# A change to a kernel

A Trainium2 kernel in Tile for eight cores. Each change is traced through the code before it is run; then its result is given, and at the end why.

## The inputs

From the reference program:

~~~python
D_MODEL = 2048
BATCH = 1
SEQ = 256
DEPTH = 1
CHUNK = 64
N_LEFT_CHUNKS = 8
BAND = (N_LEFT_CHUNKS + 1) * CHUNK
ATT_WIDTH = D_MODEL // 2
ATT_HEADS = 8
ATT_HEAD_DIM = ATT_WIDTH // ATT_HEADS
MAX_REL = 128
REL_SIZE = 2 * MAX_REL + 1
GRN_WIDTH = D_MODEL - ATT_WIDTH
GRN_HEADS = 8
GRN_KEY_DIM = GRN_WIDTH // GRN_HEADS
GRN_VAL_DIM = GRN_WIDTH // GRN_HEADS
MIX_WIDTH = ATT_WIDTH + GRN_WIDTH
IN_COLS = 3 * ATT_WIDTH + 4 * GRN_WIDTH
D_FF = -(-8 * D_MODEL // (3 * 256)) * 256
EPS = 1e-6
kernel_name = "hybrid_chunk_attn_hgrn2_block"
_drawn_inputs = setup_float32
def setup_float32(seed: int = 0) -> dict:
    key = jax.random.key(0)
    ks = jax.random.split(key, 16)
    f32 = jnp.float32
    x = jax.random.normal(ks[0], (BATCH, SEQ, D_MODEL), f32)
    norm1_gain = 1.0 + 0.02 * jax.random.normal(ks[1], (DEPTH, D_MODEL), f32)
    w_in = jax.random.normal(ks[2], (DEPTH, D_MODEL, IN_COLS), f32) * D_MODEL ** -0.5
    rel_bias = 0.1 * jax.random.normal(ks[3], (DEPTH, ATT_HEADS, REL_SIZE), f32)
    lower_bounds = 0.1 * jax.random.normal(ks[4], (DEPTH + 1, GRN_WIDTH), f32)
    grn_norm_gain = 1.0 + 0.02 * jax.random.normal(ks[5], (DEPTH, GRN_VAL_DIM), f32)
    attn_out_gain = 1.0 + 0.02 * jax.random.normal(ks[6], (DEPTH, ATT_WIDTH), f32)
    w_out = jax.random.normal(ks[7], (DEPTH, MIX_WIDTH, D_MODEL), f32) * MIX_WIDTH ** -0.5
    norm2_gain = 1.0 + 0.02 * jax.random.normal(ks[8], (DEPTH, D_MODEL), f32)
    w_gate = jax.random.normal(ks[9], (DEPTH, D_MODEL, D_FF), f32) * D_MODEL ** -0.5
    w_up = jax.random.normal(ks[10], (DEPTH, D_MODEL, D_FF), f32) * D_MODEL ** -0.5
    w_down = jax.random.normal(ks[11], (DEPTH, D_FF, D_MODEL), f32) * D_FF ** -0.5
    final_gain = 1.0 + 0.02 * jax.random.normal(ks[12], (D_MODEL,), f32)
    return {"x": x, "norm1_gain": norm1_gain, "w_in": w_in, "rel_bias": rel_bias,
            "lower_bounds": lower_bounds, "grn_norm_gain": grn_norm_gain,
            "attn_out_gain": attn_out_gain, "w_out": w_out, "norm2_gain": norm2_gain,
            "w_gate": w_gate, "w_up": w_up, "w_down": w_down, "final_gain": final_gain}
def setup_float32(seed=0):
    import zlib
    import numpy as np
    out = dict(_drawn_inputs(seed))
    spreads = {}
    factors = {'lower_bounds': 8.0,
     'grn_norm_gain': 6.814,
     'attn_out_gain': 4.566,
     'norm2_gain': 4.718,
     'final_gain': 2.903}
    for name, (base, spread) in spreads.items():
        noise = np.random.default_rng([zlib.crc32(name.encode()), seed]).standard_normal(out[name].shape)
        drawn = base * np.exp(spread * noise) if base else spread * noise
        out[name] = __import__('jax').numpy.asarray(drawn.astype(out[name].dtype))
    for name, factor in factors.items():
        out[name] = (out[name] * factor).astype(out[name].dtype)
    return out
def setup_inputs():
    return {k: jnp.asarray(v).astype(jnp.bfloat16) for k, v in setup_float32(0).items()}
~~~

## The kernel

This version passes the check below.

~~~python
import concourse.bass as bass
from concourse import mybir
BF = mybir.dt.bfloat16
F32 = mybir.dt.float32
U8 = mybir.dt.uint8
ACT = mybir.ActivationFunctionType
ALU = mybir.AluOpType
AXX = mybir.AxisListType.X
EPS = 1e-6
G8 = [list(range(8))]
A8 = ("core_a", "core_b", "hbm")
SCALE = 128 ** -0.5
SYNC = mybir.DependencyInfo(mybir.DependencyClass.Sync, mybir.DependencyReason.DATA)
def input_shard_spec():
    return {
        "rel_bias": (None, A8, None),
        "lower_bounds": (None, A8),
        "attn_out_gain": (None, A8),
        "w_out": (None, None, A8),
        "norm2_gain": (None, A8),
        "w_gate": (None, None, A8),
        "w_up": (None, None, A8),
        "w_down": (None, None, A8),
        "final_gain": (A8,),
    }
def kernel(tc, ins, outs):
    nc = tc.nc
    with tc.sbuf_pool(name="sb", bufs=1) as sb:
        with tc.manual_schedule():
            _body(tc, nc, ins, outs, sb)
def _body(tc, nc, ins, outs, sb):
    early = tc.psum_pool(name="ps", bufs=8)
    pp = early.__enter__()
    def bank(dt=F32):
        return pp.tile([128, 512 if dt == F32 else 1024], dt, name="bank", tag="bank")
    def T(name, shape, dt=BF, tag=None):
        return sb.tile(shape, dt, name=name, **({"tag": tag} if tag else {}))
    V, A, P, PE, SP = nc.vector, nc.scalar, nc.gpsimd, nc.tensor, nc.sync
    wm = T("wm", [128, 512])
    V.memset(wm[:].bitcast(F32), 0.0)
    def warm(n):
        wb = bank()
        for _ in range(n):
            PE.matmul(wb[:], lhsT=wm[:, 0:128], rhs=wm[:], start=True, stop=True)
    warm(5)
    inflight = []
    def load(out, in_, depth=4, after=(), eng=SP):
        i_ = eng.dma_start(out=out, in_=in_).ins
        deps = [d for d in after]
        if depth and len(inflight) >= depth:
            deps.append(inflight[-depth])
        for d in deps:
            tc.add_manual_dep(i_, d.name, SYNC, reason="load pacing")
        inflight.append(i_)
        return i_
    x = ins["x"][0]
    xs = T("xs", [128, 2, 2048])
    xsf = xs[:].rearrange("p h c -> p (h c)")
    xv = x.rearrange("(h p) c -> p h c", p=128)
    for c in range(4):
        load(xs[:, :, c * 512:(c + 1) * 512], xv[:, :, c * 512:(c + 1) * 512], depth=0)
    pid = SP.partition_id()
    par = pid % 2
    pr = pid // 2
    wv = ins["w_in"][0].rearrange("(k p) c -> p k c", p=128)
    winb = T("winb", [128, 3, 16, 256])
    win = [winb[:, r] for r in range(3)]
    wg_own = T("wgown", [128, 16, 128])
    tbase = [4096 - par * 1024, par * 1024, 5120 - par * 3072]
    qoff = [((pr + 3 - r) % 4) * 256 for r in range(3)]
    col = [SP.snap(tbase[r] + qoff[r]) for r in range(3)]
    gcol = SP.snap(pid * 128 + 6144)
    owncol = SP.snap(pid * 256)
    def load_win(r, k0, k1, **kw):
        load(win[r][:, k0:k1, :], wv[:, k0:k1, bass.ds(col[r], 256)], **kw)
    A.preload_act_table_set("natural_log_exp_and_others")
    g1r = T("g1r", [16, 128])
    A.dma_start(out=g1r[:], in_=ins["norm1_gain"][0].rearrange("(k p) -> k p", p=128))
    apid = A.partition_id()
    acol = A.snap((4096 - (apid % 2) * 1024) + ((apid // 2 + 3) % 4) * 256)
    for c in range(4):
        load(win[0][:, 4 * c:4 * c + 4, :], wv[:, 4 * c:4 * c + 4, bass.ds(acol, 256)], depth=0, eng=A)
    identf = T("identf", [128, 128], F32)
    P.memset(identf[:], 0.0)
    P.affine_select(out=identf[:], in_=identf[:], compare_op=ALU.not_equal, fill=1.0, base=0,
                    pattern=[[-1, 128]], channel_multiplier=1)
    ident = T("ident", [128, 128])
    V.tensor_copy(ident[:], identf[:])
    rext = nc.dram_tensor("rext", [512], BF)
    rb = ins["rel_bias"][0]
    P.dma_start(out=rext[0:257].rearrange("(o c) -> o c", o=1), in_=rb[0:1, 0:257])
    P.dma_start(out=rext[257:512].rearrange("(c o) -> c o", o=1), in_=rb[0:1, 256:257].broadcast_to([255, 1]))
    lbr = T("lbr", [128, 2])
    P.dma_start(out=lbr[:], in_=ins["lower_bounds"].rearrange("r p -> p r"))
    gn = T("gn", [128, 1])
    P.dma_start(out=gn[:], in_=ins["grn_norm_gain"].rearrange("o p -> p o"))
    ag = T("ag", [128, 1])
    P.dma_start(out=ag[:], in_=ins["attn_out_gain"].rearrange("o p -> p o"))
    g2 = T("g2", [128, 2])
    P.dma_start(out=g2[:], in_=ins["norm2_gain"][0].rearrange("(b p) -> p b", p=128))
    fg = T("fg", [128, 256])
    P.dma_start(out=fg[:], in_=ins["final_gain"][:].rearrange("(o c) -> o c", o=1).broadcast_to([128, 256]))
    anti = T("anti", [128, 128])
    P.memset(anti[:], 0.0)
    P.affine_select(out=anti[:], in_=anti[:], compare_op=ALU.not_equal, fill=1.0, base=-127,
                    pattern=[[1, 128]], channel_multiplier=1)
    cmf = T("cmf", [128, 128], F32)
    P.memset(cmf[:], 1.0)
    P.affine_select(out=cmf[:], in_=cmf[:], compare_op=ALU.is_ge, fill=0.0, base=0,
                    pattern=[[1, 128]], channel_multiplier=-1)
    ones = T("ones", [128, 128])
    V.memset(ones[:], 1.0)
    ones8 = T("ones8", [8, 128], F32)
    V.memset(ones8[:], 1.0)
    epsb = T("epsb", [128, 1], F32)
    V.memset(epsb[:], EPS)
    g1p = bank(BF)
    PE.transpose(g1p[:, 0:16], g1r[:], ident[0:16, 0:16])
    g1 = T("g1", [128, 16], F32)
    V.tensor_copy(g1[:], g1p[:, 0:16])
    sndb = T("sndb", [128, 3, 8, 256])
    rcvb = T("rcvb", [128, 3072], F32)
    snd = [sndb[:, 0], sndb[:, 0], sndb[:, 1]]
    rcv2 = [rcvb[:, 1024 * r:1024 * r + 1024].bitcast(BF).rearrange("p (s t) -> p s t", s=8) for r in range(2)]
    rcv = [rcv2[0], rcv2[0], rcv2[1]]
    for r in (0, 2):
        P.memset(snd[r].rearrange("p s t -> p (s t)").bitcast(F32), 0.0)
    hk = T("hk", [128, 2, 128])
    for b in range(2):
        src = rext[1 + 128 * b:1 + 128 * b + 128]
        P.dma_start(out=hk[:, b, :], in_=bass.AP(tensor=src.tensor, offset=src.offset, ap=[[1, 128], [1, 128]]))
    def rsqrt_mean(out, in_, n, tmp):
        p = out.shape[0]
        A.activation(tmp, in_, ACT.Ln, bias=epsb[0:p, :], scale=1.0 / n)
        A.activation(out, tmp, ACT.Exp, scale=-0.5)
    vpid = V.partition_id()
    vpr = vpid // 2
    vq = [V.snap(((vpr + 3 - r) % 4) * 2) for r in range(3)]
    ppid = P.partition_id()
    pp1 = P.snap(((ppid // 2 + 2) % 4) * 2)
    vp = [V.snap(((vpr + r + 1) % 4) * 2) for r in range(3)]
    xt = T("xt", [128, 16, 256])
    xo = T("xo", [128, 2, 2, 128], F32)
    junk = xo[:, 0].rearrange("p b t -> p (b t)").bitcast(BF)
    loc = [None] + [T(f"loc{r}", [128, 2, 256]) for r in (1, 2)]
    mx = [T(f"mx{h}", [128, 2, 128]) for h in range(2)]
    mall = [T(f"mall{h}", [128, 8, 2, 128]) for h in range(2)]
    sa = [T(f"sa{h}", [1, 128], F32) for h in range(2)]
    saall = [T(f"saall{h}", [8, 128], F32) for h in range(2)]
    x2g = [T(f"x2g{h}", [128, 2, 128]) for h in range(2)]
    h2b = T("h2b", [128, 2, 8, 2, 128])
    h2 = [h2b[:, h] for h in range(2)]
    sx = [T(f"sx{h}", [1, 128], F32) for h in range(2)]
    sxall = [T(f"sxall{h}", [8, 128], F32) for h in range(2)]
    sndf = sndb[:].rearrange("p r s t -> p (r s t)")
    ff = [sndf[:, 768 * h:768 * h + 768].rearrange("p (n t) -> p n t", n=6) for h in range(2)]
    gsb, slb, usb = [sndf[:, 1536 * i:1536 * i + 1536].bitcast(F32).rearrange("p (n t) -> p n t", n=6)
                     for i in (1, 2, 3)]
    fall = [T(f"fall{h}", [128, 8, 5, 128]) for h in range(2)]
    fall5 = [mall[0][0:64, 4 * h:4 * h + 4].rearrange("p r s t -> p (r s t)").rearrange("p (r t) -> p r t", r=8)
             for h in range(2)]
    fin = [T(f"fin{h}", [128, 129], F32) for h in range(2)]
    finall = [rcvb[:, 1032 * h:1032 * h + 1032].rearrange("p (r c) -> p r c", r=8) for h in range(2)]
    wo = T("wo", [128, 16, 256])
    wov = ins["w_out"][0].rearrange("(k p) c -> p k c", p=128)
    wgu = T("wgu", [128, 16, 2, 704])
    gv = ins["w_gate"][0].rearrange("(k p) c -> p k c", p=128)
    uv = ins["w_up"][0].rearrange("(k p) c -> p k c", p=128)
    wl = xsf[:, 0:2048].rearrange("p (k c) -> p k c", k=16)
    wd = winb[:].rearrange("p r k c -> p (r k c)").rearrange("p (r b c) -> p r b c", r=8, b=6)
    dv = ins["w_down"][0].rearrange("(r q) c -> r q c", q=704)
    def load_gu(c0, c1, **kw):
        for c in range(c0, c1):
            load(wgu[:, 2 * c:2 * c + 2, 0, :], gv[:, 2 * c:2 * c + 2, :], **kw)
            load(wgu[:, 2 * c:2 * c + 2, 1, :], uv[:, 2 * c:2 * c + 2, :])
    shared = [t[:] for t in [rcvb] + mall + saall + [h2b] + sxall + fall]
    with tc.collective(replica_groups=G8, shared_outs=shared, sems=17) as cc:
        sems = list(cc.sems)
        def send(dst, src, pattern="R p f -> S p R f", a2a=False):
            s = sems.pop(0)
            kw = {"rearrange": pattern} if a2a else {"repeat": pattern}
            inc = cc.remote_dma_broadcast_einops(dst, src, remote_sem=s, **kw)
            return (s, inc, dst)
        def recv(tok):
            cc.wait_inc(tok[0], tok[1], acquire=[tok[2]])
        ss1 = T("ss1", [128, 2, 4], F32)
        pj = [None] * 3
        def proj(r, k0, k1):
            if k0 == 0:
                pj[r] = bank()
            for k in range(k0, k1):
                for b in range(2):
                    PE.matmul(pj[r][:, b * 256:(b + 1) * 256], lhsT=win[r][:, k, b * 128:(b + 1) * 128],
                              rhs=xt[:, k, :], start=(k == 0 and b == 0), stop=(k == 15), skip_group_check=True)
        for c in range(4):
            pt = bank(BF)
            ptv = pt[:].rearrange("p (k h t) -> p k h t", k=4, h=2)
            for k in range(4):
                for h in range(2):
                    cc_ = (4 * c + k) * 128
                    PE.transpose(ptv[:, k, h, :], xs[:, h, cc_:cc_ + 128], ident[:])
            V.tensor_tensor(xt[:, 4 * c:4 * c + 3, :], pt[:, 0:768].rearrange("p (k t) -> p k t", k=3),
                            g1[:, 4 * c:4 * c + 3].unsqueeze(2).broadcast_to([128, 3, 256]), op=ALU.mult)
            A.activation(xt[:, 4 * c + 3, :], pt[:, 768:1024], ACT.Copy, scale=g1[:, 4 * c + 3:4 * c + 4])
            for h in range(2):
                A.activation(junk, xs[:, h, c * 512:(c + 1) * 512], ACT.Square, accum_out=ss1[:, h, c:c + 1])
        proj(0, 0, 16)
        def evac(r):
            src = pj[r][:].rearrange("p (b t) -> p b t", b=2)
            return V.tensor_copy(snd[r][:, bass.ds(vq[r], 2), :], src)
        for r in (1, 2):
            for c in range(4):
                load_win(r, 4 * c, 4 * c + 4)
        evac(0)
        s1 = T("s1", [128, 2], F32)
        V.tensor_reduce(s1[:], ss1[:], axis=AXX, op=ALU.add)
        rs1 = T("rs1", [128, 2], F32)
        s1t = T("s1t", [128, 2], F32)
        rsqrt_mean(rs1[:], s1[:], 2048, s1t[:])
        mq = T("mq", [1, 128])
        V.memset(mq[:], 0.0)
        V.memset(mq[:, 0:64], 1.0)
        mk = T("mk", [1, 128])
        V.memset(mk[:], 0.0)
        V.memset(mk[:, 64:128], -1e30)
        cm = T("cm", [128, 256], U8)
        for h in range(2):
            V.tensor_copy(cm[:, 128 * h:128 * h + 128], cmf[:])
            V.memset(cm[0:64, 128 * h + 64:128 * h + 128], 0)
        cmask = T("cmask", [128, 256], F32)
        V.memset(cmask[:], 1.0)
        for c in range(4):
            V.memset(cmask[:, 64 * c:64 * c + 1], 0.0)
        at = T("at", [128, 2, 128])
        V.memset(at[:], 0.0)
        lbe = T("lbe", [128, 4], F32)
        V.tensor_tensor(lbe[:, 0:1], lbr[:, 1:2], lbr[:, 0:1], op=ALU.subtract)
        A.activation(lbe[:, 0:1], lbe[:, 0:1], ACT.Exp)
        V.tensor_scalar(lbe[:, 0:1], lbe[:, 0:1], 1.0, None, op0=ALU.add)
        V.reciprocal(lbe[:, 1:2], lbe[:, 0:1])
        V.tensor_scalar(lbe[:, 2:3], lbe[:, 1:2], -1.0, 1.0, op0=ALU.mult, op1=ALU.add)
        gnf = T("gnf", [128, 1], F32)
        V.tensor_copy(gnf[:], gn[:])
        agf = T("agf", [128, 1], F32)
        V.tensor_copy(agf[:], ag[:])
        g2f = T("g2f", [128, 2], F32)
        V.tensor_copy(g2f[:], g2[:])
        proj(1, 0, 8)
        proj(1, 8, 16)
        rbp = bank()
        for h in range(2):
            PE.matmul(rbp[:, h * 128:(h + 1) * 128], lhsT=rs1[:, h:h + 1].broadcast_to([128, 128]),
                      rhs=identf[:], start=True, stop=True)
        rbc = T("rbc", [128, 256], F32)
        A.copy(rbc[:], rbp[:, 0:256])
        rbq = T("rbq", [128, 256], F32)
        P.tensor_scalar(rbq[:], rbc[:], SCALE, None, op0=ALU.mult)
        e1 = evac(1)
        a0 = send(rcv[0], snd[0], "R p S f -> S p R f", a2a=True)
        load_wg = lambda c, **kw: load(wg_own[:, 4 * c:4 * c + 4, :], wv[:, 4 * c:4 * c + 4, bass.ds(gcol, 128)], **kw)
        xown_s = T("xown_s", [128, 2, 256])
        for c in range(4):
            load_wg(c, after=[e1.ins] if c == 0 else [])
        load(xown_s[:], xv[:, :, bass.ds(owncol, 256)])
        proj(2, 0, 16)
        f32t = lambda i: xsf[:, 512 * i:512 * i + 512].bitcast(F32)
        fs, ft, kt, lf, qs, enb, qf = [f32t(i) for i in range(7)]
        recv(a0)
        fq, qr = [sndf[:, 4096 + 1024 * i:5120 + 1024 * i].bitcast(F32).rearrange("p (s t) -> p s t", s=2) for i in range(2)]
        rb2 = rbc[:].unsqueeze(1).broadcast_to([128, 2, 256])
        V.tensor_tensor(qr, rcv[0][:, bass.ds(vp[0], 2), :], rb2, op=ALU.mult)
        V.tensor_scalar(fq, qr, -40.0, None, op0=ALU.max)
        e2 = evac(2)
        for i, b_ in enumerate((rbq, rbc)):
            P.tensor_tensor(loc[1][:, i, :], rcv[1][:, bass.ds(pp1 + i, 1), :].rearrange("p o t -> p (o t)"), b_[:], op=ALU.mult)
        a2 = send(rcv[2], snd[2], "R p S f -> S p R f", a2a=True)
        qa, ka = loc[1][:, 0, :], loc[1][:, 1, :]
        A.activation(fs, fq[:, 0, :], ACT.Exp, scale=-1.0)
        A.activation(fs, fs, ACT.Ln, bias=1.0)
        A.activation(fs, fs, ACT.Exp, scale=-1.0)
        V.tensor_scalar(ft, fs, lbe[:, 2:3], lbe[:, 1:2], op0=ALU.mult, op1=ALU.add)
        A.activation(qs, fq[:, 1, :], ACT.Exp, scale=-1.0)
        A.activation(lf, ft, ACT.Ln)
        A.activation(qs, qs, ACT.Ln, bias=1.0)
        A.activation(qs, qs, ACT.Exp, scale=-1.0)
        P.tensor_scalar(kt, ft, -1.0, 1.0, op0=ALU.mult, op1=ALU.add)
        P.tensor_tensor(qf, qr[:, 1, :], qs, op=ALU.mult)
        for c in (2, 3, 0, 1):
            load(wo[:, 4 * c:4 * c + 4, :], wov[:, 4 * c:4 * c + 4, :], after=[e2.ins] if c == 2 else [])
        load(wgu[:, 0:2, 0, :], gv[:, 0:2, :])
        pp2 = PE.snap(((PE.partition_id() // 2 + 3) % 4) * 2)
        scs, nms = [], []
        for h in range(2):
            sc = bank()
            for kb in range(h + 1):
                o = sc[:, kb * 128:(kb + 1) * 128]
                PE.matmul(o, lhsT=qa[:, h * 128:(h + 1) * 128], rhs=ka[:, kb * 128:(kb + 1) * 128],
                          start=True, stop=False)
                PE.matmul(o, lhsT=hk[:, h - kb, :], rhs=anti[:], start=False, stop=(kb != h))
                if kb == h:
                    PE.matmul(o, lhsT=mq[:], rhs=mk[:], start=False, stop=True)
            nm = T(f"nm{h}", [128, 1], F32)
            V.tensor_reduce(nm[:], sc[:, 0:128 * (h + 1)], axis=AXX, op=ALU.max, negate=True)
            scs.append(sc)
            nms.append(nm)
        gp = bank()
        for k in range(16):
            PE.matmul(gp[:, 0:256], lhsT=wg_own[:, k, :], rhs=xt[:, k, :], start=(k == 0), stop=(k == 15))
        pe_, rsum, rinv, pbs, pts = [], [], [], [], []
        for h in range(2):
            nk = 128 * (h + 1)
            pe_.append(T(f"pe{h}", [128, nk], F32))
            rsum.append(T(f"rsum{h}", [128, 1], F32))
            rinv.append(T(f"rinv{h}", [128, 1], F32))
            pbs.append(T(f"pb{h}", [128, nk]))
            pts.append(T(f"pt{h}", [128, nk]))
        def softexp(h):
            A.activation(pe_[h][:], scs[h][:, 0:128 * (h + 1)], ACT.Exp, bias=nms[h][:], accum_out=rsum[h][:])
        def softnorm(h):
            V.reciprocal(rinv[h][:], rsum[h][:])
            V.tensor_scalar(pbs[h][:], pe_[h][:], rinv[h][:], None, op0=ALU.mult)
        def soft_t(h):
            ptp = bank(BF)
            for kb in range(h + 1):
                PE.transpose(ptp[:, kb * 128:(kb + 1) * 128], pbs[h][:, kb * 128:(kb + 1) * 128], ident[:])
            A.copy(pts[h][:], ptp[:, 0:128 * (h + 1)])
        bt = T("bt", [128, 256], F32)
        V.tensor_tensor_scan(bt[:], cmask[:], lf, 0.0, op0=ALU.mult, op1=ALU.add)
        gr = T("gr", [128, 256], F32)
        gc = T("gc", [128, 256], F32)
        gsg = T("gsg", [128, 256], F32)
        sg = T("sg", [128, 256], F32)
        softexp(0)
        V.tensor_tensor(gr[:], gp[:, 0:256], rbc[:], op=ALU.mult)
        P.tensor_scalar(gc[:], gr[:], -40.0, None, op0=ALU.max)
        softnorm(0)
        eb = T("eb", [128, 256], F32)
        A.activation(enb, bt[:], ACT.Exp, scale=-1.0)
        A.activation(eb[:], bt[:], ACT.Exp)
        kd = T("kd", [128, 256])
        V.tensor_tensor(kd[:], kt, enb, op=ALU.mult)
        kl = T("kl", [128, 256])
        ebl = eb[:].rearrange("p (c t) -> p c t", c=4)[:, :, 63:64]
        V.tensor_tensor(kl[:].rearrange("p (c t) -> p c t", c=4), kd[:].rearrange("p (c t) -> p c t", c=4),
                        ebl.broadcast_to([128, 4, 64]), op=ALU.mult)
        qd = T("qd", [128, 256])
        V.tensor_tensor(qd[:], qf, eb[:], op=ALU.mult)
        softexp(1)
        recv(a2)
        vtp = bank(BF)
        for i in range(2):
            for h in range(2):
                PE.transpose(vtp[:, (2 * i + h) * 128:(2 * i + h + 1) * 128],
                             rcv[2][:, bass.ds(pp2 + i, 1), h * 128:(h + 1) * 128].rearrange("p o t -> p (o t)"), ident[:])
        vt = T("vt", [128, 2, 2, 128])
        vtv = vtp[:, 0:512].rearrange("p (a b c) -> p a b c", a=2, b=2)
        for h in range(2):
            A.activation(vt[:, :, h, :], vtv[:, :, h, :], ACT.Copy, scale=rs1[:, h:h + 1])
        vi, va = vt[:, 0], vt[:, 1]
        soft_t(0)
        klp = bank(BF)
        for h in range(2):
            PE.transpose(klp[:, h * 128:(h + 1) * 128], kl[:, h * 128:(h + 1) * 128], ident[:])
        klt = T("klt", [128, 2, 128])
        V.tensor_copy(klt[:].rearrange("p h k -> p (h k)"), klp[:, 0:256])
        aps = bank()
        for h in range(2):
            PE.matmul(aps[:, h * 128:(h + 1) * 128], lhsT=kd[:, h * 128:(h + 1) * 128], rhs=qd[:, h * 128:(h + 1) * 128],
                      start=True, stop=True)
        V.copy_predicated(at[:].rearrange("p h t -> p (h t)"), cm[:], aps[:, 0:256])
        up = [bank() for _ in range(2)]
        ub = lambda c: up[c % 2][:, (c // 2) * 128:(c // 2) * 128 + 128]
        for c in range(3):
            lo = 64 * (c % 2)
            PE.matmul(ub(c), lhsT=klt[lo:lo + 64, c // 2, :], rhs=vi[lo:lo + 64, c // 2, :],
                      start=True, stop=True)
        stb = [T(f"stb{c}", [128, 128]) for c in range(3)]
        stf0 = T("stf0", [128, 128], F32)
        stf1 = T("stf1", [128, 128], F32)
        sts = [None] + stb
        sqa = [T(f"sqa{h}", [128, 128]) for h in range(2)]
        sqo = [T(f"sqo{h}", [128, 128]) for h in range(2)]
        osg = [T(f"osg{h}", [128, 128], F32) for h in range(2)]
        rso = [T(f"rso{h}", [128, 128], F32) for h in range(2)]
        rst = [T(f"rst{h}", [128, 128], F32) for h in range(2)]
        V.tensor_copy(stb[0][:], ub(0))
        A.activation(gsg[:], gc[:], ACT.Exp, scale=-1.0)
        A.activation(gsg[:], gsg[:], ACT.Ln, bias=1.0)
        A.activation(gsg[:], gsg[:], ACT.Exp, scale=-1.0)
        for h in range(2):
            hs = slice(128 * h, 128 * h + 128)
            P.tensor_tensor(sg[:, hs], gr[:, hs], gsg[:, hs], op=ALU.mult)
        softnorm(1)
        V.tensor_copy(stf0[:], ub(0))
        V.scalar_tensor_tensor(stf1[:], in0=stf0[:], scalar=eb[:, 127:128], in1=ub(1), op0=ALU.mult, op1=ALU.add)
        oa, og = [], []
        def out_rec(h):
            o = bank()
            PE.matmul(o[:, 0:128], lhsT=vi[:, h, :], rhs=at[:, h, :], start=True, stop=False)
            if h == 0:
                PE.matmul(o[:, 64:128], lhsT=sts[1][:], rhs=qd[:, 64:128], start=False, stop=True)
            else:
                PE.matmul(o[:, 0:64], lhsT=sts[2][:], rhs=qd[:, 128:192], start=False, stop=False)
                PE.matmul(o[:, 64:128], lhsT=sts[3][:], rhs=qd[:, 192:256], start=False, stop=True)
            og.append(o)
            A.activation(sqo[h][:], o[:, 0:128], ACT.Square)
            sso = bank()
            PE.matmul(sso[:, 0:128], lhsT=ones[:], rhs=sqo[h][:], start=True, stop=True)
            return sso
        def out_att(h):
            o = bank()
            for kb in range(h + 1):
                PE.matmul(o[:, 0:128], lhsT=va[:, kb, :], rhs=pts[h][:, kb * 128:(kb + 1) * 128],
                          start=(kb == 0), stop=(kb == h))
            oa.append(o)
            A.activation(sqa[h][:], o[:, 0:128], ACT.Square)
            V.tensor_scalar(mx[h][:, 0, :], o[:, 0:128], agf[:], None, op0=ALU.mult)
        def att_sq(h):
            o = bank()
            PE.matmul(o[0:1, 0:128], lhsT=ones[:, 0:1], rhs=sqa[h][:], start=True, stop=True)
            V.tensor_copy(sa[h][:], o[0:1, 0:128])
        a_sa, a_mx = [], []
        def finish_mix(h, sso):
            rsqrt_mean(rso[h][:], sso[:, 0:128], 128, rst[h][:])
            V.tensor_tensor(osg[h][:], og[h][:, 0:128], sg[:, h * 128:(h + 1) * 128], op=ALU.mult)
            att_sq(h)
            a_sa.append(send(saall[h][:], sa[h][:], "R p f -> S (R p) f"))
            m = V.scalar_tensor_tensor(mx[h][:, 1, :], in0=osg[h][:], scalar=gnf[:], in1=rso[h][:],
                                       op0=ALU.mult, op1=ALU.mult)
            a_mx.append(send(mall[h][:].rearrange("p r a t -> p r (a t)"), mx[h][:].rearrange("p a t -> p (a t)")))
            return m
        out_att(0)
        sso0 = out_rec(0)
        m0 = finish_mix(0, sso0)
        V.scalar_tensor_tensor(stb[2][:], in0=stf1[:], scalar=eb[:, 191:192], in1=ub(2), op0=ALU.mult, op1=ALU.add)
        V.tensor_copy(stb[1][:], stf1[:])
        soft_t(1)
        sso1 = out_rec(1)
        out_att(1)
        m1 = finish_mix(1, sso1)
        pxo = bank(BF)
        for h in range(2):
            for b in range(2):
                PE.transpose(pxo[:, (2 * h + b) * 128:(2 * h + b + 1) * 128],
                             xown_s[:, h, b * 128:(b + 1) * 128], ident[:])
        V.tensor_copy(xo[:].rearrange("p a b t -> p (a b t)"), pxo[:, 0:512])
        warm(7)
        gu = [(c, s_) for c in range(8) for s_ in (0, 1)]
        def load_gu2(n, **kw):
            for _ in range(n):
                c, s_ = gu.pop(0)
                load(wgu[:, 2 * c:2 * c + 2, s_, :], (gv, uv)[s_][:, 2 * c:2 * c + 2, :], **kw)
                kw.pop("after", None)
        gu.pop(0)
        load_gu2(3, after=[m1.ins])
        x2b, a_h2, a_sx, rrs = [], [], [], []
        for h in range(2):
            recv(a_mx[h])
            yv = [bank()[:, 0:256].rearrange("p (b t) -> p b t", b=2) for _ in range(2)]
            for s in (1, 0):
                for b in range(2):
                    for r in range(8):
                        PE.matmul(yv[s][:, b, :], lhsT=wo[:, 8 * s + r, b * 128:(b + 1) * 128],
                                  rhs=mall[h][:, r, s, :], start=(r == 0), stop=(r == 7))
                if s == 1:
                    recv(a_sa[h])
                    rp = bank()
                    PE.matmul(rp[:, 0:128], lhsT=ones8[:], rhs=saall[h][:], start=True, stop=True)
                    rr = T(f"rr{h}", [128, 2, 128], F32, tag="rr")
                    V.tensor_tensor(rr[:], yv[1], xo[:, h], op=ALU.add)
                    rrg = T(f"rrg{h}", [128, 2, 128], F32, tag="rrg")
                    V.tensor_tensor(rrg[:], rr[:], g2f[:].unsqueeze(2).broadcast_to([128, 2, 128]), op=ALU.mult)
            ra = T(f"ra{h}", [128, 128], F32)
            rat = T(f"rat{h}", [128, 128], F32)
            rsqrt_mean(ra[:], rp[:, 0:128], 1024, rat[:])
            ta = T(f"ta{h}", [128, 2, 128], F32, tag="ta")
            V.tensor_tensor(ta[:], yv[0], ra[:].unsqueeze(1).broadcast_to([128, 2, 128]), op=ALU.mult)
            for b in range(2):
                xg = V.scalar_tensor_tensor(x2g[h][:, b, :], in0=ta[:, b, :], scalar=g2f[:, b:b + 1], in1=rrg[:, b, :],
                                            op0=ALU.mult, op1=ALU.add)
            a_h2.append(send(h2[h].rearrange("p r a t -> p r (a t)"), x2g[h][:].rearrange("p a t -> p (a t)")))
            x2 = T(f"x2{h}", [128, 2, 128])
            V.tensor_tensor(x2[:], ta[:], rr[:], op=ALU.add)
            load_gu2(1 if h == 0 else 11, after=[xg.ins])
            sqx = T(f"sqx{h}", [128, 2, 128])
            A.activation(sqx[:], x2[:], ACT.Square)
            if h == 0:
                warm(1)
            ssx = bank()
            for b in range(2):
                PE.matmul(ssx[0:1, 0:128], lhsT=ones[:, 0:1], rhs=sqx[:, b, :], start=(b == 0), stop=(b == 1))
            V.tensor_copy(sx[h][:], ssx[0:1, 0:128])
            a_sx.append(send(sxall[h][:], sx[h][:], "R p f -> S (R p) f"))
            x2b.append(x2)
        for c in range(8):
            V.tensor_copy(wl[:, 2 * c:2 * c + 2, :].rearrange("p k (s f) -> p k s f", s=2),
                          wgu[:, 2 * c:2 * c + 2, :, 640:704])
        for r in range(8):
            load(wd[:, r, 0:5, :], dv[r, 0:640, :].rearrange("(b p) c -> p b c", p=128))
        load(wd[0:64, :, 5, :], dv[:, 640:704, :].rearrange("r p c -> p r c"))
        r2s = [T(f"r2{h}", [128, 128], F32) for h in range(2)]
        r2t = T("r2t", [128, 128], F32)
        def rstd2(h):
            recv(a_sx[h])
            rp = bank()
            PE.matmul(rp[:, 0:128], lhsT=ones8[:], rhs=sxall[h][:], start=True, stop=True)
            rsqrt_mean(r2s[h][:], rp[:, 0:128], 2048, r2t[:])
        def glu(h, gp_, up_, np_, f0, n):
            rb_ = r2s[h][0:np_, :].unsqueeze(1).broadcast_to([np_, n, 128])
            gs, sl, us = [t_[0:np_, f0:f0 + n, :] for t_ in (gsb, slb, usb)]
            V.tensor_tensor(gs, gp_.rearrange("p (n t) -> p n t", n=n), rb_, op=ALU.mult)
            A.activation(sl, gs, ACT.Silu)
            V.tensor_tensor(us, up_.rearrange("p (n t) -> p n t", n=n), rb_, op=ALU.mult)
            V.tensor_tensor(ff[h][0:np_, f0:f0 + n, :], us, sl, op=ALU.mult)
        def wcol(i, k):
            if i == 10:
                return wl[:, k, :]
            return wgu[:, k, i % 2, 128 * (i // 2):128 * (i // 2) + 128]
        a_ff, a_f5 = [], []
        def send_ff(h):
            a_ff.append(send(fall[h][:].rearrange("p r a t -> p r (a t)"), ff[h][:, 0:5, :].rearrange("p a t -> p (a t)")))
        def send_f5(h):
            a_f5.append(send(fall5[h], ff[h][0:64, 5, :]))
        early.__exit__(None, None, None)
        late = tc.psum_pool(name="ps2", bufs=1)
        pp = late.__enter__()
        bank = lambda: pp.tile([128, 512], F32, name="misc", tag="misc", bufs=2)
        bk = [pp.tile([128, 512], F32, name=f"fb{j}") for j in range(6)]
        order = (10, 8, 9, 0, 1, 2, 3, 4, 5, 6, 7)
        KB = 6
        def up_mm(i, k, h):
            c = (i % 2) * 256 + 128 * h
            PE.matmul(bk[i // 2][:, c:c + 128], lhsT=wcol(i, k), rhs=h2b[:, h, k // 2, k % 2, :],
                      start=(k == 0 and i % 2 == 0 and h == 0), stop=(k == 15), skip_group_check=True)
        for h in range(2):
            recv(a_h2[h])
            for k in range(KB):
                for i in range(10):
                    up_mm(i, k, h)
        for h in range(2):
            rstd2(h)
        A.preload_act_table_set("silu_and_others")
        for k in range(KB, 16):
            if k == 12:
                for kk in range(KB):
                    for h in range(2):
                        up_mm(10, kk, h)
            for i in order:
                if i == 10 and k < 12:
                    continue
                up_mm(i, k, 0)
            if k == 12:
                for kk in range(KB, 12):
                    up_mm(10, kk, 0)
        def blk(i, h, p0=0, p1=128):
            c = (i % 2) * 256 + 128 * h
            return bk[i // 2][p0:p1, c:c + 128]
        def glu_blk(h, j):
            if j == 5:
                glu(h, blk(10, h, 0, 64), blk(10, h, 64, 128), 64, 5, 1)
                send_f5(h)
            else:
                glu(h, blk(2 * j, h), blk(2 * j + 1, h), 128, j, 1)
        for j in (5, 4, 0, 1, 2, 3):
            glu_blk(0, j)
        send_ff(0)
        for j in (5, 4, 0, 1, 2, 3):
            for i in ((10,) if j == 5 else (2 * j, 2 * j + 1)):
                for k in range(KB, 16):
                    up_mm(i, k, 1)
            glu_blk(1, j)
        A.preload_act_table_set("natural_log_exp_and_others")
        send_ff(1)
        for h in range(2):
            yd = bank()
            o = yd[:, 0:256]
            for b in range(2):
                PE.matmul(yd[:, b * 128:(b + 1) * 128], lhsT=x2b[h][:, b, :], rhs=ident[:], start=(b == 0), stop=False,
                          skip_group_check=True)
            recv(a_f5[h])
            for r in range(8):
                PE.matmul(o, lhsT=fall5[h][:, r, :], rhs=wd[0:64, r, 5, :], start=False, stop=False,
                          skip_group_check=True)
            recv(a_ff[h])
            for r in range(8):
                for b in range(5):
                    PE.matmul(o, lhsT=fall[h][:, r, b, :], rhs=wd[:, r, b, :], start=False, stop=(r == 7 and b == 4),
                              skip_group_check=True)
            jk = T(f"jk{h}", [128, 256], F32, tag="jk")
            A.activation(jk[:], o, ACT.Square, accum_out=fin[h][:, 128:129])
            V.tensor_tensor(fin[h][:, 0:128].bitcast(BF), o, fg[:], op=ALU.mult)
            a_fin = send(finall[h], fin[h][:])
            recv(a_fin)
            sf = T(f"sf{h}", [128, 1], F32)
            V.tensor_reduce(sf[:], finall[h][:, :, 128:129].rearrange("p r o -> p (r o)"), axis=AXX, op=ALU.add)
            rf = T(f"rf{h}", [128, 1], F32)
            rft = T(f"rft{h}", [128, 1], F32)
            rsqrt_mean(rf[:], sf[:], 2048, rft[:])
            yo_ = xs[:, h, :].rearrange("p (r c) -> p r c", r=8)
            V.tensor_scalar(yo_, finall[h][:, :, 0:128].bitcast(BF), rf[:], None, op0=ALU.mult)
            SP.dma_start(out=outs[0][0, h * 128:(h + 1) * 128, :], in_=xs[:, h, :])
        late.__exit__(None, None, None)
~~~

## The check

Each version is built for the chip and then run in the instruction-level simulator with its race detector on. The run must end, and the outputs must be finite and agree with the reference within bounds. A version can fail by a data race, a semaphore race, a deadlock, NaN or inf, wrong values, a read of memory that it has not written, or a refusal by the build. The simulator fills memory that was never written with NaN and refuses most reads of bytes that still belong to an earlier tile. Tile gives a tile its slot at its first write; tiles of one tag take their slots in the order in which the code first writes them, while other ready work may be reordered; a deadlock over slots is found when the kernel is built. The race detector takes semaphore waits and drains, with what follows from them, as order. Queue order serves between TensorE's matmuls and transposes, except in the row-tile case below; on another engine it does not order a compute instruction's write after an earlier compute instruction's read, whatever the distance. It also counts as data races, when nothing orders them, two engines on one PSUM bank and 32-partition quadrant, reads included; two matmuls from different row tiles of one tiling mode into one bank and quadrant; and two Pool instructions in which different Q7 cores both read or both write the same 16 partitions, the cores being counted from each operand's start partition. A wait on an engine's compute instruction covers its earlier compute instructions. Most reads of SBUF or PSUM bytes last written under another tensor's name are refused, padding included.

## Change 1, to the kernel above

~~~diff
--- before.py
+++ after.py
@@ -29,17 +29,22 @@
         with tc.manual_schedule():
             _body(tc, nc, ins, outs, sb)
 def _body(tc, nc, ins, outs, sb):
-    early = tc.psum_pool(name="ps", bufs=8)
-    pp = early.__enter__()
-    def bank(dt=F32):
-        return pp.tile([128, 512 if dt == F32 else 1024], dt, name="bank", tag="bank")
+    with tc.psum_pool(name="ps", bufs=1) as pp:
+        _stages(tc, nc, ins, outs, sb, pp)
+def _stages(tc, nc, ins, outs, sb, pp):
+    turn = [0, 8]
+    def bank(dt=F32, j=None):
+        if j is None:
+            j = 7 - turn[0] % turn[1]
+            turn[0] += 1
+        return pp.tile([128, 512 if dt == F32 else 1024], dt, name=f"bank{j}", tag=f"bank{j}")
     def T(name, shape, dt=BF, tag=None):
         return sb.tile(shape, dt, name=name, **({"tag": tag} if tag else {}))
     V, A, P, PE, SP = nc.vector, nc.scalar, nc.gpsimd, nc.tensor, nc.sync
     wm = T("wm", [128, 512])
     V.memset(wm[:].bitcast(F32), 0.0)
-    def warm(n):
-        wb = bank()
+    def warm(n, wj=None):
+        wb = bank(j=wj)
         for _ in range(n):
             PE.matmul(wb[:], lhsT=wm[:, 0:128], rhs=wm[:], start=True, stop=True)
     warm(5)
@@ -287,7 +292,7 @@
         P.tensor_tensor(qf, qr[:, 1, :], qs, op=ALU.mult)
         for c in (2, 3, 0, 1):
             load(wo[:, 4 * c:4 * c + 4, :], wov[:, 4 * c:4 * c + 4, :], after=[e2.ins] if c == 2 else [])
-        load(wgu[:, 0:2, 0, :], gv[:, 0:2, :])
+        load_gu(0, 1)
         pp2 = PE.snap(((PE.partition_id() // 2 + 3) % 4) * 2)
         scs, nms = [], []
         for h in range(2):
@@ -306,6 +311,11 @@
         gp = bank()
         for k in range(16):
             PE.matmul(gp[:, 0:256], lhsT=wg_own[:, k, :], rhs=xt[:, k, :], start=(k == 0), stop=(k == 15))
+        pxo = bank(BF)
+        for h in range(2):
+            for b in range(2):
+                PE.transpose(pxo[:, (2 * h + b) * 128:(2 * h + b + 1) * 128],
+                             xown_s[:, h, b * 128:(b + 1) * 128], ident[:])
         pe_, rsum, rinv, pbs, pts = [], [], [], [], []
         for h in range(2):
             nk = 128 * (h + 1)
@@ -435,63 +445,65 @@
         V.scalar_tensor_tensor(stb[2][:], in0=stf1[:], scalar=eb[:, 191:192], in1=ub(2), op0=ALU.mult, op1=ALU.add)
         V.tensor_copy(stb[1][:], stf1[:])
         soft_t(1)
+        A.copy(xo[:].rearrange("p a b t -> p (a b t)"), pxo[:, 0:512])
+        warm(3)
         sso1 = out_rec(1)
         out_att(1)
         m1 = finish_mix(1, sso1)
-        pxo = bank(BF)
-        for h in range(2):
-            for b in range(2):
-                PE.transpose(pxo[:, (2 * h + b) * 128:(2 * h + b + 1) * 128],
-                             xown_s[:, h, b * 128:(b + 1) * 128], ident[:])
-        V.tensor_copy(xo[:].rearrange("p a b t -> p (a b t)"), pxo[:, 0:512])
-        warm(7)
+        warm(1)
         gu = [(c, s_) for c in range(8) for s_ in (0, 1)]
         def load_gu2(n, **kw):
             for _ in range(n):
                 c, s_ = gu.pop(0)
                 load(wgu[:, 2 * c:2 * c + 2, s_, :], (gv, uv)[s_][:, 2 * c:2 * c + 2, :], **kw)
                 kw.pop("after", None)
-        gu.pop(0)
-        load_gu2(3, after=[m1.ins])
+        gu.pop(0), gu.pop(0)
+        load_gu2(1, after=[m0.ins])
         x2b, a_h2, a_sx, rrs = [], [], [], []
-        for h in range(2):
+        sqx = [T(f"sqx{h}", [128, 2, 128]) for h in range(2)]
+        def sum_x2(h, j):
+            ssx = bank(j=j)
+            for b in range(2):
+                PE.matmul(ssx[0:1, 0:128], lhsT=ones[:, 0:1], rhs=sqx[h][:, b, :], start=(b == 0), stop=(b == 1))
+            V.tensor_copy(sx[h][:], ssx[0:1, 0:128])
+            a_sx.append(send(sxall[h][:], sx[h][:], "R p f -> S (R p) f"))
+        for h in range(2):
+            jb = 5 * h
+            recv(a_sa[h])
+            rp = bank(j=jb)
+            PE.matmul(rp[:, 0:128], lhsT=ones8[:], rhs=saall[h][:], start=True, stop=True)
+            ra = T(f"ra{h}", [128, 128], F32)
+            rat = T(f"rat{h}", [128, 128], F32)
+            rag = T(f"rag{h}", [128, 2, 128], F32, tag="rag")
+            rsqrt_mean(ra[:], rp[:, 0:128], 1024, rat[:])
+            for b in range(2):
+                A.activation(rag[:, b, :], ra[:], ACT.Copy, scale=g2f[:, b:b + 1])
             recv(a_mx[h])
-            yv = [bank()[:, 0:256].rearrange("p (b t) -> p b t", b=2) for _ in range(2)]
-            for s in (1, 0):
+            yv = [bank(j=jb + 1 + s_)[:, 0:256].rearrange("p (b t) -> p b t", b=2) for s_ in range(2)]
+            for s_ in (1, 0):
                 for b in range(2):
                     for r in range(8):
-                        PE.matmul(yv[s][:, b, :], lhsT=wo[:, 8 * s + r, b * 128:(b + 1) * 128],
-                                  rhs=mall[h][:, r, s, :], start=(r == 0), stop=(r == 7))
-                if s == 1:
-                    recv(a_sa[h])
-                    rp = bank()
-                    PE.matmul(rp[:, 0:128], lhsT=ones8[:], rhs=saall[h][:], start=True, stop=True)
+                        PE.matmul(yv[s_][:, b, :], lhsT=wo[:, 8 * s_ + r, b * 128:(b + 1) * 128],
+                                  rhs=mall[h][:, r, s_, :], start=(r == 0), stop=(r == 7))
+                if s_ == 1:
                     rr = T(f"rr{h}", [128, 2, 128], F32, tag="rr")
                     V.tensor_tensor(rr[:], yv[1], xo[:, h], op=ALU.add)
                     rrg = T(f"rrg{h}", [128, 2, 128], F32, tag="rrg")
                     V.tensor_tensor(rrg[:], rr[:], g2f[:].unsqueeze(2).broadcast_to([128, 2, 128]), op=ALU.mult)
-            ra = T(f"ra{h}", [128, 128], F32)
-            rat = T(f"rat{h}", [128, 128], F32)
-            rsqrt_mean(ra[:], rp[:, 0:128], 1024, rat[:])
+            tag_ = T(f"tag{h}", [128, 2, 128], F32, tag="tag")
+            V.tensor_tensor(tag_[:], yv[0], rag[:], op=ALU.mult)
+            xg = V.tensor_tensor(x2g[h][:], tag_[:], rrg[:], op=ALU.add)
+            a_h2.append(send(h2[h].rearrange("p r a t -> p r (a t)"), x2g[h][:].rearrange("p a t -> p (a t)")))
             ta = T(f"ta{h}", [128, 2, 128], F32, tag="ta")
             V.tensor_tensor(ta[:], yv[0], ra[:].unsqueeze(1).broadcast_to([128, 2, 128]), op=ALU.mult)
-            for b in range(2):
-                xg = V.scalar_tensor_tensor(x2g[h][:, b, :], in0=ta[:, b, :], scalar=g2f[:, b:b + 1], in1=rrg[:, b, :],
-                                            op0=ALU.mult, op1=ALU.add)
-            a_h2.append(send(h2[h].rearrange("p r a t -> p r (a t)"), x2g[h][:].rearrange("p a t -> p (a t)")))
             x2 = T(f"x2{h}", [128, 2, 128])
             V.tensor_tensor(x2[:], ta[:], rr[:], op=ALU.add)
-            load_gu2(1 if h == 0 else 11, after=[xg.ins])
-            sqx = T(f"sqx{h}", [128, 2, 128])
-            A.activation(sqx[:], x2[:], ACT.Square)
+            load_gu2(1 if h == 0 else 12, after=[xg.ins])
+            A.activation(sqx[h][:], x2[:], ACT.Square)
+            x2b.append(x2)
+            warm(3, wj=4)
             if h == 0:
-                warm(1)
-            ssx = bank()
-            for b in range(2):
-                PE.matmul(ssx[0:1, 0:128], lhsT=ones[:, 0:1], rhs=sqx[:, b, :], start=(b == 0), stop=(b == 1))
-            V.tensor_copy(sx[h][:], ssx[0:1, 0:128])
-            a_sx.append(send(sxall[h][:], sx[h][:], "R p f -> S (R p) f"))
-            x2b.append(x2)
+                sum_x2(0, 3)
         for c in range(8):
             V.tensor_copy(wl[:, 2 * c:2 * c + 2, :].rearrange("p k (s f) -> p k s f", s=2),
                           wgu[:, 2 * c:2 * c + 2, :, 640:704])
@@ -521,11 +533,8 @@
             a_ff.append(send(fall[h][:].rearrange("p r a t -> p r (a t)"), ff[h][:, 0:5, :].rearrange("p a t -> p (a t)")))
         def send_f5(h):
             a_f5.append(send(fall5[h], ff[h][0:64, 5, :]))
-        early.__exit__(None, None, None)
-        late = tc.psum_pool(name="ps2", bufs=1)
-        pp = late.__enter__()
-        bank = lambda: pp.tile([128, 512], F32, name="misc", tag="misc", bufs=2)
-        bk = [pp.tile([128, 512], F32, name=f"fb{j}") for j in range(6)]
+        turn[1] = 2
+        bk = [bank(j=j) for j in range(5)]
         order = (10, 8, 9, 0, 1, 2, 3, 4, 5, 6, 7)
         KB = 6
         def up_mm(i, k, h):
@@ -537,6 +546,9 @@
             for k in range(KB):
                 for i in range(10):
                     up_mm(i, k, h)
+                if h == 0 and k == 1:
+                    sum_x2(1, 5)
+        bk.append(bank(j=5))
         for h in range(2):
             rstd2(h)
         A.preload_act_table_set("silu_and_others")
@@ -599,4 +611,3 @@
             yo_ = xs[:, h, :].rearrange("p (r c) -> p r c", r=8)
             V.tensor_scalar(yo_, finall[h][:, :, 0:128].bitcast(BF), rf[:], None, op0=ALU.mult)
             SP.dma_start(out=outs[0][0, h * 128:(h + 1) * 128, :], in_=xs[:, h, :])
-        late.__exit__(None, None, None)
~~~

### Trace

1. The diff, in order.
 - The `bufs=8` pool with one tag becomes eight tags `bank0`..`bank7` with `bufs=1`. `bank()` picks `7 - turn % 8`.
 - `warm` takes an optional bank.
 - `load_gu(0, 1)` replaces the single gate load, so both halves of `wgu[:, 0:2]` are loaded.
 - The `pxo` transposes move up behind `gp`. Their evacuation becomes `A.copy(xo, pxo)` after `soft_t(1)`, followed by `warm(3)`; `warm(7)` becomes `warm(1)`.
 - The `gu` pops and the load counts change.
 - The mix loop uses fixed banks, with new tiles `rag`, `tag` and two `sqx`. `sum_x2` is split out.
 - The late pool goes: `bk` takes banks 0..4 and then 5, and the remaining calls alternate on two banks.

2. Loads. `load_gu(0,1)` issues c=0 gate and up. `gu` has 16 entries; two are popped, then 1 + 1 + 12 = 14 are loaded. All 16 blocks are written once. `load_gu` is defined before its use. This closes by the count.

3. Bank turns, counted by hand as the code executes:
 - `warm(5)` 0→7; `g1p` 1→6; `pt` c=0..3 at 2..5→5,4,3,2.
 - `proj(0)` 6→1; `proj(1,0,8)` 7→0, and `proj(1,8,16)` takes none.
 - `rbp` 8→7; `proj(2)` 9→6; `sc` 10,11→5,4; `gp` 12→3; `pxo` 13→2.
 - `vtp` 14→1; `soft_t(0)` 15→0; `klp` 16→7; `aps` 17→6; `up` 18,19→5,4.
 - `out_att(0)` 20→3; `out_rec(0)` `o` 21→2 and `sso` 22→1; `att_sq(0)` 23→0.
 - `soft_t(1)` 24→7; `warm(3)` 25→6; `out_rec(1)` 26→5 and 27→4; `out_att(1)` 28→3; `att_sq(1)` 29→2; `warm(1)` 30→1.

4. With one slot per tag, each tile's first write needs its predecessor released, so the predecessor's last reader matters.
 - `up` on 5 and 4 follows `sc0` and `sc1`. `softexp(0)` and `softexp(1)` stand earlier in the code, so these close.
 - `out_att(0)` on 3 follows `gp`, whose reader `V.tensor_tensor(gr[:], gp...)` stands earlier.
 - `sso` on 1 follows `vtp`, read by the `vt` activations, also earlier.
 - `out_rec(1)` on 5 follows `up[0]`, whose last reader is `stb[2]` with `ub(2)`, placed before `soft_t(1)`. It closes.

5. Bank 2 at turn 21: is `pxo` (turn 13) released by then? Its only reader is `A.copy(xo[:]..., pxo[:, 0:512])`. That line stands after `soft_t(1)`, and so after `out_rec(0)`. The first write of the new tile is `PE.matmul(o[:, 0:128], lhsT=vi[:, h, :], rhs=at[:, h, :], start=True, stop=False)` for h=0. It needs bank 2, hence that copy.

6. Can the copy run first? The body runs under `tc.manual_schedule()`, so the written order on each engine is the order to trace. ScalarE's written order is:
 - `sqa[0]`;
 - `A.activation(sqo[h][:], o[:, 0:128], ACT.Square)`, which reads the new bank 2 tile;
 - the Ln and Exp of `finish_mix(0)`;
 - `A.copy(pts[1], ptp)` of `soft_t(1)`;
 - the `pxo` copy.

 The Square waits for the matmul of step 5, the matmul for the release of `pxo`, and the release for the copy, which sits behind the Square. The Trainium skill's PSUM page gives the ScalarE queue as strict FIFO, so the copy cannot overtake at run time.

7. A second edge closes the same cycle. `A.copy(pts[1])` needs the `soft_t(1)` transposes, and these stand behind `out_rec(0)` on TensorE, whose MATMULs start in program order by the same page. Even without the Square, the copy lies behind work that `out_rec(0)` must precede. Only a hoist of the `pxo` copy over these ScalarE instructions, made at build, would open the cycle. Its data are ready early, so a free scheduler could do it. The printed mode is the manual one, and nothing there asks for such a move.

8. Did the earlier form have this wait? There `pxo` was allocated after `finish_mix(1)`, and its copy followed directly. No tile needed its slot between transpose and copy. The wait is new.

9. Mix loop banks.
 - h=0 uses 0, 1 and 2 after `att_sq(0)`, `warm(1)` and `att_sq(1)`, all with earlier readers or none. Warm uses 4 and the sum uses 3.
 - h=1 uses 5, 6 and 7; their earlier tiles, `og[1]`, warm and the `soft_t(1)` tile, are read before. Warm on 4 follows its own kind. `sum_x2(1,5)` follows `rp`, read by the Ln in `rsqrt_mean`.
 - These close.

10. Late banks. `bk[0..4]` on 0..4 are first written after `recv(a_h2[0])`. `sum_x2(1, 5)` finishes with bank 5 before `bk[5]` is written, because the early loop runs `i` only to 9. `rstd2` takes turns 31 and 32, giving 6 and 7, after the `yv` reads of h=1. These close.

11. Operands and semaphores.
 - `rag` is an SBUF ScalarE output with scale `g2f[:, b:b+1]`, an fp32 [128,1] operand. `tag_` takes `yv[0]` from PSUM and `rag` from SBUF, so only one PSUM input. `rag[1]` waits for the read by `tag_` h=0, which precedes it.
 - Sends: a0, a2 and seven pairs make 16 of 17. Moving `a_sx[1]` changes only the pop order, alike on every core, and `rstd2` still follows it. No race is seen.

12. Weighing. One fault was found: the bank 2 slot cycle between `pxo` and `o` of `out_rec(0)`. In written order it is met on every run, and it concerns slots, so the build should find it before anything executes. The remaining doubt is whether the builder hoists the ready `A.copy`. The forecast is a deadlock.

Verdict before the run: it deadlocks (chance of passing: 13 in 100).

### Result

The version deadlocked.

~~~text
concourse.bass_interp.DeadlockException: Deadlock detected!
Tile bank2_564 (needed by I-565, InstMatmult from kernel.py::409) is waiting for a slot of tag 'bank2' (without tag= or offset=, a tile's tag is its name) of pool 'ps' (bufs=1); all of that tag's slots are held by bank2_473.
If the tiles on a line above must be live at the same time, raise bufs= for their tag or give some of them another tag.
Core 0, ins I-566, InstMatmult from kernel.py::411 deadlocked waiting for instruction I-565, InstMatmult from kernel.py::409 to start in instruction I-566
Core 0, ins I-567, InstActivation from kernel.py::416 deadlocked waiting for instruction I-565, InstMatmult from kernel.py::409 to complete in instruction I-567
Core 0, ins I-567, InstActivation from kernel.py::416 deadlocked waiting for instruction I-566, InstMatmult from kernel.py::411 to complete in instruction I-567
Core 0, ins I-569, InstMatmult from kernel.py::418 deadlocked waiting for instruction I-567, InstActivation from kernel.py::416 to complete in instruction I-569
Core 0, ins I-569, InstMatmult from kernel.py::418 deadlocked waiting for instruction I-566, InstMatmult from kernel.py::411 to start in instruction I-569
Core 0, ins I-570, InstActivation from kernel.py::139 deadlocked waiting for instruction I-569, InstMatmult from kernel.py::418 to complete in instruction I-570
Core 0, ins I-570, InstActivation from kernel.py::139 deadlocked waiting for instruction I-567, InstActivation from kernel.py::416 to start in instruction I-570
Core 0, ins I-571, InstActivation from kernel.py::140 deadlocked waiting for instruction I-570, InstActivation from kernel.py::139 to complete in instruction I-571
Core 0, ins I-572, InstTensorTensor from kernel.py::435 deadlocked waiting for instruction I-567, InstActivation from kernel.py::416 to complete in instruction I-572
Core 0, ins I-572, InstTensorTensor from kernel.py::435 deadlocked waiting for instruction I-566, InstMat
~~~

## Trying a fix

Steps 5 to 7 found it: bank2_473 is pxo, bank2_564 the o of out_rec(0), I-565 its first matmul and I-567 its Square. ScalarE needs the pxo copy before out_att(0), which keeps the early transposes, the bank turns and warm(3).

~~~diff
--- before.py
+++ after.py
@@ -440,4 +440,5 @@
             a_mx.append(send(mall[h][:].rearrange("p r a t -> p r (a t)"), mx[h][:].rearrange("p a t -> p (a t)")))
             return m
+        A.copy(xo[:].rearrange("p a b t -> p (a b t)"), pxo[:, 0:512])
         out_att(0)
         sso0 = out_rec(0)
@@ -446,5 +447,4 @@
         V.tensor_copy(stb[1][:], stf1[:])
         soft_t(1)
-        A.copy(xo[:].rearrange("p a b t -> p (a b t)"), pxo[:, 0:512])
         warm(3)
         sso1 = out_rec(1)
~~~

The copy now waits only for the pxo transposes and the xown_s load, neither behind out_rec(0), so bank2 is released before I-565. The other turns, recounted, have their last readers earlier. The patch takes no bank and no SBUF. What remains is the change's own 2 KiB per partition for rag and tag, which a hand total puts about 1 KiB below the limit, or a race that the deadlock hid. A pass is likely. Chance of passing: 84 in 100.

The patched version passed the check.

The run confirms that the earlier copy breaks the slot cycle, that `rag` and `tag` fit, and that no second fault shows; the patched version was not run on a chip. The Squares of `out_att(0)` and `out_rec(0)` now stand behind the copy and the `xown_s` load. "The copy now waits only for the pxo transposes and the xown_s load" leaves out ScalarE's own order: the copy also stands behind the ScalarE instructions written before it, none of which depends on `out_rec(0)`. "ScalarE needs the pxo copy before out_att(0)" is too strict: between `out_att(0)` and `sso0 = out_rec(0)` would also break it.

## Why change 1 failed

With one slot per tag, the last reader of the old tile must stand, in its engine's written order, ahead of everything that depends on the first write of the next tile. This follows from the code's one-slot tags and `tc.manual_schedule()`, and the message bears it out. Before the change these lines were protected by place: `pxo` was created after `finish_mix(1)` and copied at once.

On a chip. The build stops while the instructions are being ordered, so no program exists and nothing reaches a chip.

The trace in hindsight. Steps 5 and 6 decided it, and step 7 rightly adds a second edge. Step 12's doubt whether the builder would hoist the ready copy is settled: it did not.

Four side remarks are false. Step 1 calls the two `sqx` tiles new, but `sqx0` and `sqx1` exist before the change too; only their creation moves out of the loop. Step 9 says that the earlier tiles of banks 5, 6 and 7 "are read before", but the one on bank 6, from `warm(3)`, has no reader; its place closes all the same. Step 9's "Warm on 4 follows its own kind" fails for h=0, where bank 4 last held `sso` of `out_rec(1)` (turn 27); its reader, the Ln in `finish_mix(1)`, stands earlier, so that place closes too. Step 11's "Moving `a_sx[1]` changes only the pop order" is untrue, since the order stays h2, sx, h2, sx in both versions. The 16 sends of 17 recount correctly. The patched version keeps every bank turn of step 3, and its pass agrees with the closings of steps 4, 9 and 10.

To carry over. When a shared PSUM tag is split into fixed one-slot tags, find the next tile on each bank and check that every reader of the old tile stands, in its engine's written order, before anything that depends on the first write of that next tile, and that no reader itself waits for that write.
